# A change to a kernel

A Trainium2 kernel in raw Bass. Each change is traced through the code before it is run; then its result is given, and at the end why.

## The inputs

From the reference program:

~~~python
D_MODEL = 1024
BATCH = 1
SEQ = 1024
DEPTH = 2
N_MIXERS = 3
POOL_WINDOWS = (2, 4, 8, 16)
POOL_GROUPS = len(POOL_WINDOWS)
POOL_GROUP_DIM = D_MODEL // POOL_GROUPS
SGU_CHUNK = 128
SGU_WIDTH = D_MODEL
SGU_HEAD_DIM = 128
SGU_HEADS = SGU_WIDTH // SGU_HEAD_DIM
MLA_HEADS = 16
MLA_Q_LORA = 256
MLA_KV_LORA = 128
MLA_NOPE = 128
MLA_ROPE = 64
MLA_V = 128
ROPE_THETA = 10000.0
Q_BLOCK = 128
D_FF = 4 * D_MODEL
RMS_EPS = 1e-6
LN_EPS = 1e-5
MAX_POS_OFFSET = 4096
N_POOL_LAYERS = len(range(0, DEPTH, N_MIXERS))
N_SGU_LAYERS = len(range(1, DEPTH, N_MIXERS))
N_MLA_LAYERS = len(range(2, DEPTH, N_MIXERS))
DEPTH_2 = 1
GRID_W = 64
HEAD_DIM = 64
D_MIX = D_MODEL
A_HEADS = 8
A_KV_HEADS = 2
B_HEADS = 8
A_WIDTH = A_HEADS * HEAD_DIM
A_KV_WIDTH = A_KV_HEADS * HEAD_DIM
B_WIDTH = B_HEADS * HEAD_DIM
SPLITS = (A_WIDTH, A_KV_WIDTH, A_KV_WIDTH, A_WIDTH, B_WIDTH, B_WIDTH, B_WIDTH, B_WIDTH)
D_IN = sum(SPLITS)
AXIS_DIM = HEAD_DIM // 2
ROPE_PAIRS = AXIS_DIM // 2
def setup_inputs(seed=0):
    out = dict(first_inputs(seed))
    for name, value in second_inputs(seed + 1).items():
        if name != "x":
            out[name + "_2"] = value
    return out
def setup_inputs(seed=0):
    import zlib
    import numpy as np
    out = dict(_drawn_inputs(seed))
    spreads = {}
    factors = {'sgu_ln_g': 4.222,
     'sgu_ln_b': 8.0,
     'sgu_b_s': 2.808,
     'norm_gain_2': 8.0,
     'q_norm_a_2': 8.0,
     'k_norm_a_2': 8.0,
     'na_rpb_2': 35.89,
     'final_norm_gain_2': 7.776}
    for name, (base, spread) in spreads.items():
        noise = np.random.default_rng([zlib.crc32(name.encode()), seed]).standard_normal(out[name].shape)
        drawn = base * np.exp(spread * noise) if base else spread * noise
        out[name] = __import__('jax').numpy.asarray(drawn.astype(out[name].dtype))
    for name, factor in factors.items():
        out[name] = (out[name] * factor).astype(out[name].dtype)
    return out
~~~

## The kernel

This version passes the check below. Parts that the changes do not touch are left out, as marked.

~~~python
import concourse.bass as bass
import numpy as np
from concourse import mybir
F32 = mybir.dt.float32
F32R = mybir.dt.float32r
ALU = mybir.AluOpType
ACT = mybir.ActivationFunctionType
AX_X = mybir.AxisListType.X
P = 128
S = 1024
D = 1024
KT = D // P
NH = 2
H = S // NH
F = 4 * D
UC = 256
UNIT = KT * UC
CHUNKS = F // UC
FT = UC // P
MODS = 6 * KT
# ... lines 21 to 50 left out
STEPS = ("start opening prepare ahead split weights_lo ada mods norm pool up down values normalise_v spatial gates mix "
         "resplit spill project scale_x rotation heads v_a silu plain vals attend_start attend attend_end "
         "finish").split()
class Tally:
    def __init__(self):
        self.n = dict.fromkeys("u w c uc un a d t h b q s st n sp ada mod x g o ol r v v2 vg".split(), 0)
# ... lines 57 to 88 left out
def build(nc, x_in, cols_in, const_in, ada_w, pool_w, sgu_in, sgu_ws, sgu_bs, sgu_out, w1, w2,
# ... lines 90 to 104 left out
    mod = sb("mod", [P, 2, MODS])
# ... lines 106 to 210 left out
    def tile(order, i):
        return (i // KT, i % KT) if order == "down" else (i % 4 // 2, 2 * (i // 4) + i % 2)
    def sums(order, hf):
        return SUM if order == "down" or hf == 0 else SUM2
    def adds(order, i):
        return sum(1 <= tile(order, n)[1] < KT - 1 for n in range(i + 1))
    def complete(order, hf):
        return KT * (hf + 1) if order == "down" else 14 + 2 * hf
    def pooled_tile(n):
        return KT - 2 - n // 2 * 2 + n % 2
    def mod_columns(cc):
        return Dn[:, 0, cc * KT:cc * KT + KT] if cc < 2 else A[:, 0, cc * KT:cc * KT + KT]
    def row_bank(cc, h):
        return PS_ALL[0:1, (2, 4, 0)[cc] + h, :]
# ... lines 225 to 233 left out
    d_ready, d_free = sem("d_ready"), sem("d_free")
# ... lines 235 to 249 left out
    ada_half, ada_sum, mod_done = sem("ada_half"), sem("ada_sum"), sem("mod_done")
# ... lines 251 to 275 left out
    def src_in(w, c):
        return w.rearrange("(k p) n -> p k n", p=P)[:, :, bass.ds(c * UC, UC)]
    def src_values(c, kh):
        return sgu_in.rearrange("(k p) n -> p k n", p=P)[:, 4 * kh:4 * kh + 4, D + c * H:D + (c + 1) * H]
    def src_w2(l, c):
        return w2[l].rearrange("(q p) n -> p q n", p=P)[:, bass.ds(c * FT, FT), :]
    def src_ada(l, cc, q):
        return ada_w[l].rearrange("(k p) n -> p k n", p=P)[:, 2 * q:2 * q + 2, bass.ds(cc * D, D)]
# ... lines 284 to 288 left out
        return [(w, before)] if before else []
    def banks(n):
        tiles = (n + P - 1) // P
        return [(0, 0, tiles // 2), (1, tiles // 2, tiles - tiles // 2)]
    def probs_t(x, u, kind, k, m):
        k += neighbourhood(u % QT)[0] // 2 if kind == "B" else 0
        return x[:, (u // 4) % 2, k:k + m, (u % 4) * P:(u % 4 + 1) * P]
    def key_tiles(kind, g):
        return range(KT) if kind == "A" else range(2 * (g % 2), 2 * (g % 2) + 6)
    def width(kind, u):
        return S if kind == "A" else neighbourhood(u % QT)[1] * GRID
    def nothing(T, *_):
        pass
    def walk(eng, parts):
        do = {**dict.fromkeys(STEPS, nothing), **parts}
        T = Tally()
        def ada(l, cc, q):
            do["ada"](T, l, cc, q)
            T.add(u=1, ada=1)
        def mods(l, cc):
            do["mods"](T, l, cc)
            T.add(mod=1)
        def split(src, kind=None):
            do["split"](T, src)
            if kind != "down":
                do["weights_lo"](T, T.n["u"], T.n["w"], 0, 2)
            T.add(u=1, w=1)
            T.n["uc"], T.n["un"] = T.n["un"], T.n["u"]
        def stores(kind, *args):
            n, dmas = {"heads": lambda what, j, nf: (2 * nf, 2 if what == "q" else 8), "plain": lambda *_: (4, 2),
                       "vals": lambda head, at, n: (QT, 4 if n == P else 2)}[kind](*args)
            for i in range(n):
                T.stored[(T.n["o"] + i) % SLOTS] += dmas
        def step(kind, nxt, counts, *args):
            if nxt is not None:
                split(nxt, kind)
            else:
                T.n["uc"] = T.n["un"]
            do[kind](T, *args)
            if "o" in counts:
                stores(kind, *args)
            T.add(c=1, **counts)
        def norm(which, order="down"):
            do["norm"](T, which, order)
            count_norm(which == 4)
            T.add(b=16, h=16, g=1)
        A4 = dict(a=4, t=4, h=4)
        D16 = dict(d=16)
        def count_norm(dual=False):
            T.add(q=2 * KT, s=0 if dual else 12, st=2 * KT if dual else 4, n=2)
        do["start"](T)
        do["opening"](T)
        T.add(q=KT)
        do["pool"](T)
        T.add(u=21, ada=8, mod=4, w=2, c=1, b=16, g=1, d=16)
        T.n["un"] = T.n["u"]
        def mlp(l, ada_passes):
            def up(par, nxt, first=False):
                step("up", nxt, A4, par, first)
            def down(par, nxt, ahead=4):
                step("down", nxt, D16, mod[:, l, 5 * KT:6 * KT], par, ahead)
            def passes(first, count, with_ada):
                def body(i):
                    for half_pass in range(2):
                        c = 2 * (i + first) + half_pass
                        if with_ada:
                            ada(1, i, 2 * half_pass)
                            ada(1, i, 2 * half_pass + 1)
                        up(1 - half_pass, src_w2(l, c))
                        down(half_pass, src_in(w1[l], c + 2))
                    if with_ada:
                        mods(1, i)
                per = dict(u=4, uc=4, un=4, w=4, c=4, a=8, d=32, t=8, h=8)
                if with_ada:
                    per.update(u=8, uc=8, un=8, ada=4, mod=1)
                T.loop(eng, count, per, body)
            split(src_in(w1[l], 1))
            if ada_passes:
                for q in range(4):
                    ada(0, 5, q)
# ... lines 369 to 378 stand in the diff
        mlp(0, 6)
        step("down", src_values(0, 0), D16, mod[:, 0, 5 * KT:6 * KT], 1, 0, 2)
        do["spill"](T)
        T.add(sp=1)
        norm(2)
        split(src_values(0, 1))
        do["values"](T, 0, range(1))
        T.add(a=1)
        split(src_values(1, 0))
        do["values"](T, 0, range(1, 8))
        T.add(a=7)
        split(src_values(1, 1))
        do["values"](T, 1, range(5))
        T.add(a=5)
        split(src_in(sgu_in, 0))
        do["values"](T, 1, range(5, 8))
        T.add(a=3, c=4)
        do["spatial"](T)
        def mix(j):
            do["mix"](T, j)
            T.add(d=4)
        do["normalise_v"](T)
        for j in range(4):
            do["prepare"](T, j)
            T.add(h=4)
            step("gates", src_in(sgu_in, j + 1) if j < 3 else src_in(sgu_out, 0), dict(a=4), j)
            mix(j)
        do["resplit"](T)
        T.add(h=2 * KT)
        for j in range(4):
            step("project", src_in(sgu_out, j + 1) if j < 3 else src_in(w1[1], 0), dict(d=4),
                 j, mod[:, 1, 2 * KT:3 * KT], j == 0, 3)
        norm(3, "project")
        do["rotation"](T)
        mlp(1, 0)
        step("down", src_in(w_in2, 0), D16, mod[:, 1, 5 * KT:6 * KT], 1, 0, 4)
        do["spill"](T)
        T.add(sp=1)
        norm(4)
        ahead = [src_in(w_in2, c) for c in range(1, 13)] + [src_in(w_out2, c) for c in range(4)] + [LOADED] * 2
        for T.lead in range(2):
            do["ahead"](T, ahead[T.lead])
        T.lead = 2
        def nxt(j):
            return ahead[j + T.lead]
        for j in range(2):
            step("heads", nxt(j), dict(a=4, o=4, ol=4, r=4), "q", j, FT)
        step("heads", nxt(2), dict(a=2, o=2, ol=2, r=2), "k", 0, 1)
        T.add(c=-1)
        do["v_a"](T)
        T.add(a=2)
        do["vals"](T, 0, P, P)
        stores("vals", 0, P, P)
        T.add(c=1, d=8, o=8, ol=8)
        for j in (3, 4):
            step("silu", nxt(j), dict(a=4), j - 3)
        for j in (5, 6):
            step("plain", nxt(j), dict(d=4, o=4, ol=4), "q", 8 + 4 * (j - 5))
        for j in (7, 8):
            step("plain", nxt(j), dict(d=4, o=4, ol=4), "k", 4 + 4 * (j - 7))
        for j in (9, 10):
            step("vals", nxt(j), dict(d=8, o=8, ol=8), 4 + 4 * (j - 9), 0, UC)
        for j in (11, 12):
            step("silu", nxt(j) if j < 12 else None, dict(a=4), 2 + j - 11)
        do["attend_start"](T)
        for kind in "AB":
            def pair(i, first=False, last=False, kind=kind):
                do["attend"](T, kind, i, ("A" if kind == "B" else None) if first else kind, last)
                T.add(v=PAIR, v2=2 * PAIR, vg=4)
            pair(0, first=True)
            T.loop(eng, 2, dict(v=PAIR, v2=2 * PAIR, vg=4), lambda i: pair(i + 1))
            pair(3, last=True)
        do["attend_end"](T)
        split(nxt(12))
        do["resplit"](T)
        T.add(h=2 * KT)
        for j in range(4):
            step("project", nxt(13 + j) if j < 3 else None, dict(d=4), j, ones[:, 0:KT], j == 0, 5)
        do["scale_x"](T)
        count_norm()
        T.add(x=2 * KT)
# ... lines 460 to 462 left out
    def load_head(eng, T, kind, i, e, what, ahead=0):
# ... lines 464 to 489 left out
    with block:
        @block.sync
        def _(sync):
# ... lines 493 to 505 left out
            def pool(T):
                for u in range(21):
                    if u == 8:
                        sync.dma_start(PW[:].rearrange("p (a n) -> p a n", a=KT), src_pool).then_inc(pool_w_loaded, 16)
                    src = src_in(w1[0], 0) if u == 20 else src_ada(0, u // 4, u % 4)
# ... lines 511 to 520 left out
            def spatial(T):
                sync.wait_ge(mod_done, T("mod"))
# ... lines 523 to 607 left out
            def rotation(T):
                sync.wait_ge(d_free, T("d"))
                sync.wait_ge(mod_done, T("mod"))
# ... lines 611 to 618 left out
            walk(sync, dict(start=start, ahead=load, ada=lambda T, l, cc, q: load(T, src_ada(l, cc, q)),
# ... lines 620 to 623 left out
        def _(pool):
# ... lines 625 to 636 left out
            def add_squares(T, order, i):
# ... lines 638 to 645 left out
                else:
                    reach(pool, stat_done, T("st", 2 * hf if order == "down" else 0))
                first = SQ[:, (i - 1) % 2, :] if k == 1 else acc_sum[:]
                nc.gpsimd.tensor_tensor(acc_sum[:], first, SQ[:, i % 2, :], ALU.add).then_inc(sum_done, 1)
            def constant_term():
# ... lines 651 to 656 left out
                pool.wait_ge(mod_done, 1)
                nc.gpsimd.tensor_tensor(shift[:].rearrange("p (g d) -> p g d", d=2),
                                        mod[:, 0, 0:KT].rearrange("p (g d) -> p g d", d=2),
# ... lines 660 to 673 left out
            def down(T, gate, par, ahead, then=None):
                if then not in (None, 4):
                    for i in range(2 * KT):
                        add_squares(T, "down", i)
# ... lines 678 to 754 left out
            walk(pool, dict(start=start, opening=opening, pool=pool_step, down=down,
# ... lines 756 to 758 left out
        def _(act):
# ... lines 760 to 793 left out
            def norm_hi(T, which, n):
                hf, k = n // KT, n % KT
                shift = 0.0 if which == 4 else mod[:, which // 2, (which % 2) * 3 * KT + k:(which % 2) * 3 * KT + k + 1]
                act.wait_ge(tb_ready, T("b", n + 1))
                nc.scalar.activation(Hhi[:, k, half(hf)], NB[:, n % 4, :], ACT.Identity, bias=shift).then_inc(hi_done, 1)
            def completed(T, order, i, at, then):
                act.wait_ge(d_free, at)
                square(T, order, i, then == 4, 6 if then == 1 else 0)
                if order == "down":
# ... lines 803 to 820 left out
            def copy_row(cc):
                act.wait_ge(row_ready, cc + 1)
                act.wait_ge(unit_done, 4 * cc + 4)
                for h in range(2):
                    nc.scalar.activation((rows[0:1, cc, half(h)] if cc < 2 else row2[0:1, 0, half(h)]),
                                         row_bank(cc, h), ACT.Copy).then_inc(row_copied, 1)
# ... lines 827 to 831 left out
            def pool(T):
# ... lines 833 to 842 left out
                act.wait_ge(mod_done, 2)
# ... lines 844 to 851 left out
            def norm(T, which, order):
# ... lines 853 to 857 left out
                for n in range(3 if order == "down" else 0, 2 * KT):
                    norm_hi(T, which, n)
            def down(T, gate, par, ahead, then=None):
                if then is not None:
                    for i in range(2 * KT):
                        completed(T, "down", i, T("d", i + 1), then)
# ... lines 864 to 870 left out
            def up(T, par, first):
                for hf in range(NH):
                    for f in range(FT):
                        i = hf * FT + f
                        act.wait_ge(a_ready, T("a", i + 1))
                        if first and i == 0:
                            act.wait_ge(lo_done, T("h"))
                        reach(act, ta_ready, T("t", i - 1))
                        nc.scalar.activation(TB[:, i % 2, :], up_bank(i, first), ACT.Relu).then_inc(a_free, 1)
                        act.wait_ge(a_free, T("a", i + 1))
                        act.wait_ge(lo_done, T("h", i - 1))
                        nc.scalar.activation(TA[:, i % 2, :], TB[:, i % 2, :], ACT.Square).then_inc(ta_ready, 1)
                        act.wait_ge(ta_ready, T("t", i + 1))
                        nc.scalar.activation(Mhi[:, par, f, half(hf)], TA[:, i % 2, :], ACT.Copy).then_inc(hi_done, 1)
# ... lines 885 to 966 left out
                    nc.scalar.activation(VF[:, hf, :], A[:, hf, :], ACT.Copy).then_inc(a_free, 1)
            def vals(T, head, at, n):
                for i in range(QT):
                    slot = slot_for(T, i)
                    act.wait_ge(d_ready, T("d", i + 1))
                    nc.scalar.activation(OH[:, slot, 0:n], Dn[:, i % 4, 0:n], ACT.Copy).then_inc(out_hi, 1)
            def silu(T, j):
                for i in range(4):
                    hf, f = i // 2, i % 2
                    act.wait_ge(a_ready, T("a", i + 1))
                    act.wait_ge(out_lo, T.n["r"])
                    nc.scalar.activation(X[:, j * FT + f, half(hf)], A[:, i % 2, :], ACT.Silu).then_inc(a_free, 1)
            def exp(T, u, kind, n):
                act.wait_ge(max_done, T("v", u + 1))
                reach(act, t_ready, T("v2", 2 * u - 2))
                scores = SB_[:, 2 * (u % 2):2 * (u % 2) + 2, :].rearrange("p b n -> p (b n)")[:, 0:n]
                if kind == "B":
                    scores = SC[:, u % 2, 0:n]
                nc.scalar.activation(PE_[:, u % 2, 0:n], scores, ACT.Exp, bias=neg_max[:, u % 4:u % 4 + 1],
                                     accum_out=den[:, u % 4:u % 4 + 1]).then_inc(exp_done, 1)
            def probs_hi(T, u, kind):
                for g, first, m in banks(width(kind, u)):
                    act.wait_ge(t_ready, T("v2", 2 * u + g + 1))
                    if u % 4 == 0:
                        reach(act, o_ready, T("vg", u // 4 - 1))
                    nc.scalar.activation(probs_t(PTh, u, kind, first, m), TP[:, g, 0:m * P]
                                         .rearrange("p (k q) -> p k q", q=P), ACT.Copy).then_inc(th_done, 1)
            def lower_half(T, g):
                act.wait_ge(o_ready, T("vg", g + 1))
                reach(act, os_done, T("vg", g - 1))
                nc.scalar.activation(OT[0:HD, g % 2, :], OB[HD:P, g % 2, :], ACT.Copy).then_inc(ot_done, 1)
            def attend(T, kind, i, before, last):
                for u in range(PAIR):
                    for w, k in lagged(u, 8, kind, before):
                        if w % 4 == 3:
                            lower_half(T, w // 4)
                    for w, k in lagged(u, 3, kind, before):
                        probs_hi(T, w, k)
                    for w, k in lagged(u, 1, kind, before):
                        exp(T, w, k, width(k, w))
            def attend_end(T):
                probs_hi(T, -3, "B")
                exp(T, -1, "B", width("B", -1))
                for u in (-2, -1):
                    probs_hi(T, u, "B")
                lower_half(T, -2)
                lower_half(T, -1)
            walk(act, dict(start=start, prepare=prepare, v_a=v_a, split=split, opening=opening,
                           norm=norm, pool=pool, up=up, down=down, values=values, gates=gates,
                           normalise_v=normalise_v, resplit=resplit, project=project, scale_x=scale_x, heads=heads,
                           vals=vals, silu=silu, plain=plain, attend=attend, attend_end=attend_end))
        @block.vector
        def _(dve):
            own = [0]
            def chained(instruction):
                own[0] += 1
                instruction.then_inc(dve_own, 1)
                dve.wait_ge(dve_own, own[0])
            def start(T):
                dve.wait_ge(c_ready, 1)
            def ada(T, l, cc, q, into=None):
                s = T.n["u"] % STAGES
                total = acc if into is None else into
                if q == 0 and into is None:
                    reach(dve, ada_sum, T("mod"))
                dve.wait_ge(stage_in[s], T.fill() * 16)
                reach(dve, unit_done, T("u"))
                if q == 0:
                    nc.vector.tensor_scalar(out=total[:], in0=stage[:, s, 0:D], scalar1=c_act[:, 0:1], scalar2=None,
                                            op0=ALU.mult).then_inc(ada_half, 1)
                else:
                    nc.vector.scalar_tensor_tensor(out=total[:], in0=stage[:, s, 0:D], scalar=c_act[:, 2 * q:2 * q + 1],
                                                   in1=total[:], op0=ALU.mult, op1=ALU.add).then_inc(ada_half, 1)
                dve.wait_ge(ada_half, T("ada", 1))
                nc.vector.scalar_tensor_tensor(out=total[:], in0=stage[:, s, D:2 * D],
                                               scalar=c_act[:, 2 * q + 1:2 * q + 2], in1=total[:], op0=ALU.mult,
                                               op1=ALU.add).then_inc(unit_done, 1)
            def mods(T, l, cc):
                dve.wait_ge(ada_sum, T("mod", 1))
                b = COLS[f"ada_b{l}"][0]
                sums_of = mod_columns(cc) if T.n["mod"] in (2, 3) else B6[:, 0:KT]
                nc.vector.tensor_tensor(mod[:, l, bass.ds(cc * KT, KT)], sums_of,
                                        cols[:, bass.ds(cc * KT + b, KT)], ALU.add).then_inc(mod_done, 1)
            def weights_lo(T, u, w, first, after):
                if first == 0:
                    dve.wait_ge(w_hi, T("w", 1 + w - T.n["w"]))
                at = slice(first * UNIT // 2, after * UNIT // 2)
                ins = nc.vector.tensor_tensor(Wlo[:, w % 2, at], stage[:, u % STAGES, at],
                                              Whi[:, w % 2, at].bitcast(F32), ALU.subtract)
                if after == 2:
                    ins.then_inc(unit_done, 1)
            def make_gain(T, which):
                if which == 4:
                    nc.vector.tensor_scalar(out=g_sq[:, :, 0], in0=col("final_g"), scalar1=0.0, scalar2=1.0,
                                            op0=ALU.mult, op1=ALU.add).then_inc(g_sq_ready, 1)
                    nc.vector.tensor_tensor(g_sq[:, :, 1], col("final_g"), col("final_g"),
                                            ALU.mult).then_inc(g_sq_ready, 1)
                    nc.vector.tensor_tensor(gain[:, 4, :], col("final_g"), col("gain2"), ALU.mult).then_inc(gain_ready, 1)
                    return
                l, sc = which // 2, (which % 2) * 3 * KT + KT
                dve.wait_ge(mod_done, T("mod"))
                nc.vector.scalar_tensor_tensor(out=gain[:, which, :], in0=mod[:, l, sc:sc + KT], scalar=1.0,
                                               in1=col(("mix_g", "mlp_g")[which % 2] + str(l)), op0=ALU.add,
                                               op1=ALU.mult).then_inc(gain_ready, 1)
            def invert(T, hf, dual=False):
                if dual:
                    dve.wait_ge(stat_done, T("st", complete("down", hf)))
                    reach(dve, std_ready, T("n", hf))
                    dve.wait_ge(std1_ready, hf + 1)
                    nc.vector.tensor_scalar(out=both[:], in0=pair_of(hf, 0), scalar1=EPS, scalar2=None,
                                            op0=ALU.mult).then_inc(dve_own, 1)
                    own[0] += 1
                    dve.wait_ge(dve_own, own[0])
                    nc.vector.tensor_tensor(both[:], both[:], pair_of(hf, 1), ALU.add) \
                        .then_inc(both_ready, 1)
                dve.wait_ge(std_ready, T("n", hf + 1))
                reach(dve, rstd_ready, T("n", hf))
                nc.vector.reciprocal(rstd[:], std[:]).then_inc(rstd_own, 1)
            def opening(T):
                dve.wait_ge(const_loaded, 16)
                for hf in range(NH):
                    dve.wait_ge(x_std, hf + 1)
                    nc.vector.reciprocal(std1[:, hf, :], std1[:, hf, :]).then_inc(x_rstd, 1)
            def normed(n):
                k = pooled_tile(n)
                for hf, bank in enumerate((B7, B6)):
                    dve.wait_ge(x_spread, hf + 1)
                    if n >= 2:
                        reach(dve, po_ready, n - 1)
                    nc.vector.scalar_tensor_tensor(out=PH[:, n % 2, PAD + hf * H:PAD + (hf + 1) * H],
                                                   in0=X[:, k, half(hf)], scalar=0.5 if k < 2 else 1.0, in1=bank,
                                                   op0=ALU.mult, op1=ALU.mult).then_inc(tb_ready, 1)
            def pooled_pair(n):
                k, x = pooled_tile(n), PH[:, n % 2]
                dve.wait_ge(tb_ready, 2 * n + 2)
                nc.vector.tensor_tensor(PO[:, k, 1:S], x[:, PAD:PAD + S - 1], x[:, PAD + 1:PAD + S], ALU.subtract)
                nc.vector.tensor_tensor(PO[:, k, 0:1], x[:, PAD:PAD + 1], x[:, PAD:PAD + 1],
                                        ALU.subtract).then_inc(po_ready, 1)
            def pooled(n):
                k = pooled_tile(n)
                group, last, reach_back = k // 2, PH[:, n % 2, :], 1
                dve.wait_ge(set_ready, 6)
                dve.wait_ge(tb_ready, 2 * n + 2)
                for j in range(group + 1):
                    chained(nc.vector.tensor_tensor(PS[:, j % 2, PAD:], last[:, PAD:],
                                                    last[:, PAD - reach_back:PAD + S - reach_back], ALU.add))
                    last, reach_back = PS[:, j % 2, :], 2 * reach_back
                chained(nc.vector.scalar_tensor_tensor(out=PO[:, k, :], in0=last[:, PAD:],
                                                       scalar=1.0 / WINDOWS[group], in1=PH[:, n % 2, PAD:],
                                                       op0=ALU.mult, op1=ALU.subtract))
                chained(nc.vector.tensor_tensor(PF[:], last[:, PAD:PAD + 16],
                                                con("invc")[:, group * 16:(group + 1) * 16], ALU.mult))
                nc.vector.tensor_tensor(PO[:, k, 0:16], PF[:], PH[:, n % 2, PAD:PAD + 16],
                                        ALU.subtract).then_inc(po_ready, 1)
            def first_mods(count, *columns):
                dve.wait_ge(ada_sum, count)
                for cc in columns:
                    at = slice(cc * KT, (cc + 1) * KT)
                    ins = nc.vector.tensor_tensor(mod[:, 0, at], mod_columns(cc), col("ada_b0")[:, at], ALU.add)
                ins.then_inc(mod_done, 1)
            def pool(T):
                for n in range(6):
                    normed(n)
                    pooled(n)
                    if n == 4:
                        first_mods(1, 0, 1)
                        T.add(mod=1)
                        make_gain(T, 0)
                        T.add(mod=-1)
# ... lines 1136 to 1143 left out
                dve.wait_ge(mod_done, 2)
                chained(nc.vector.tensor_tensor(pg[:], mod[:, 0, 2 * KT:3 * KT], col("pool_scale"), ALU.mult))
# ... lines 1146 to 1156 left out
                T.add(mod=2)
                mods(T, 0, 3)
                add_pooled(3)
                T.add(mod=1)
                mods(T, 0, 4)
                T.add(u=-20, ada=-8, mod=-3)
# ... lines 1163 to 1182 left out
            def norm_lo(T, which, n):
                hf, k = n // KT, n % KT
                shift = 0.0 if which == 4 else mod[:, which // 2, (which % 2) * 3 * KT + k:(which % 2) * 3 * KT + k + 1]
# ... lines 1186 to 1198 left out
            def norm(T, which, order):
                begun = 3 if order == "down" else 0
# ... lines 1201 to 1210 left out
            def up(T, par, first):
                for hf in range(NH):
                    for f in range(FT):
                        split_lo(T, hf * FT + f, Mlo[:, par, f, half(hf)], Mhi[:, par, f, half(hf)])
# ... lines 1215 to 1228 left out
            def down(T, gate, par, ahead, then=None):
                add_to_x(T, gate, then, split_at=(4, 6))
# ... lines 1231 to 1449 left out
            walk(dve, dict(start=start, prepare=prepare, ada=ada, mods=mods, weights_lo=weights_lo,
                           opening=opening, norm=norm, pool=pool, up=up, down=down, values=values,
# ... lines 1452 to 1454 left out
        def _(pe):
# ... lines 1456 to 1465 left out
            def ada(T, l, cc, q):
                pass
            def mods(T, l, cc, total=None):
                pe.wait_ge(unit_done, T("u"))
                reach(pe, mod_done, T("mod"))
                sums_of = mod_columns(cc) if T.n["mod"] in (2, 3) else B6[:, 0:KT]
# ... lines 1472 to 1489 left out
            def both_stats(T, i):
                hf, k = tile("down", i)
# ... lines 1492 to 1504 left out
            def completed(T, i, then):
                if i == 2:
                    reach(pe, mod_done, T("mod"))
# ... lines 1508 to 1510 left out
                elif i == 9:
                    first_seven(T, "down", 0)
                elif i == 10:
                    eighth(T, "down", 0)
# ... lines 1515 to 1517 left out
            def ada_rows(u):
                cc, q = u // 4, u % 4
# ... lines 1520 to 1524 left out
                for k in range(2):
                    for h in range(2):
                        ins = nc.tensor.matmul(row_bank(cc, h), c_act[:, 2 * q + k:2 * q + k + 1],
# ... lines 1528 to 1532 left out
            def turn_rows(cc):
                pe.wait_ge(row_copied, 2 * cc + 2)
                row = rows[0:1, cc] if cc < 2 else row2[0:1, 0]
                for j in range(KT):
                    ins = nc.tensor.matmul(mod_columns(cc)[:, j:j + 1], row[:, j * P:(j + 1) * P], ones[0:1, 0:1],
# ... lines 1538 to 1570 left out
            def pool_group(T, j):
                g = 3 - j
                for i in range(4):
# ... lines 1574 to 1581 left out
                    if n == 13:
                        T.add(u=20, mod=3)
                        mods(T, 0, 4, acc2)
                        T.add(u=-20, mod=-3)
# ... lines 1586 to 1590 left out
            def pool(T):
# ... lines 1592 to 1594 left out
                pe.wait_ge(mod_done, 1)
# ... lines 1596 to 1598 left out
                T.add(u=16, mod=2)
                mods(T, 0, 3)
                T.add(u=-16, mod=-2)
                pool_group(T, 2)
                pool_group(T, 3)
            def up(T, par, first=False):
                pe.wait_ge(unit_done, T("uc"))
                for hf in range(NH):
                    if first:
                        for k in range(KT):
                            pe.wait_ge(lo_done, T("h", hf * KT + k + 1 - 2 * KT))
                            for f in range(FT):
                                tile_of_up(T, hf, f, k, True)
                        continue
                    for f in range(FT):
                        reach(pe, a_free, T("a", hf * FT + f - A_BANKS + 1))
                        for k in range(KT):
                            tile_of_up(T, hf, f, k, False)
# ... lines 1617 to 1621 left out
            def down(T, gate, par, ahead, then=None):
                pe.wait_ge(unit_done, T("uc"))
                for hf in range(NH):
                    for k in range(KT):
                        i = hf * KT + k
                        reach(pe, d_free, T("d", i - D_BANKS + 1))
                        for f in range(FT):
                            if i == 0:
                                pe.wait_ge(lo_done, T("h", -ahead))
                            ins = product(Dn[:, i % D_BANKS, :], weights(T, f * D + k * P),
                                          (Mhi[:, par, f, half(hf)], Mlo[:, par, f, half(hf)]), f == 0, f == FT - 1)
                        ins.then_inc(d_ready, 1)
                        if then is not None:
                            completed(T, i, then)
# ... lines 1636 to 1845 left out
            walk(pe, dict(start=start, v_a=v_a, ada=ada, mods=mods, opening=opening, norm=norm,
                          pool=pool, up=up, down=down, spatial=spatial, values=values, gates=up, mix=mix,
                          project=project, scale_x=scale_x, heads=heads, vals=vals,
                          silu=lambda T, j: up(T, 0), plain=plain, attend_start=attend_start,
# ... lines 1850 to 1882 left out
def kernel(**inputs):
# ... lines 1884 to 1887 left out
    arrays = {
# ... lines 1889 to 1900 left out
        "w1": g["mlp_w1"],
# ... lines 1902 to 1915 left out
~~~

## The check

Each version is built for the chip and then run in the instruction-level simulator with its race detector on. The run must end, and the outputs must be finite and agree with the reference within bounds. A version can fail by a data race, a semaphore race, a deadlock, NaN or inf, wrong values, a read of memory that it has not written, or a refusal by the build. The simulator fills memory that was never written with NaN and refuses most reads of bytes that still belong to an earlier tile.

## Change 1, to the kernel above

~~~diff
--- before.py
+++ after.py
@@ -369,10 +369,14 @@
             do["up"](T, 0, True)
             T.add(c=1, **A4)
             if ada_passes:
-                T.n["un"] = T.n["u"]
+                up(1, src_w2(l, 0))
                 mods(0, 5)
-                passes(0, ada_passes, True)
-            passes(ada_passes, CHUNKS // 2 - 1 - ada_passes, False)
+                down(0, src_in(w1[l], 2))
+                up(0, src_w2(l, 1))
+                down(1, src_in(w1[l], 3))
+                passes(1, ada_passes, True)
+            else:
+                passes(0, CHUNKS // 2 - 1, False)
             up(1, src_w2(l, CHUNKS - 2))
             down(0, src_w2(l, CHUNKS - 1))
         norm(1, "project")
~~~

### Trace

1. Inventory of the single hunk.
 - `T.n["un"] = T.n["u"]` is removed. It touched the target of the PE wait on `unit_done`.
 - `up(1, src_w2(l, 0))` now precedes `mods(0, 5)`. This touches Whi/Wlo, A, Mhi/Mlo parity 1, B6 and `mod[:, 0, 40:48]`.
 - `down(0)`, `up(0)` and `down(1)` are peeled by hand after `mods(0, 5)`.
 - `passes(0, 6, True)` plus `passes(6, 1, False)` becomes `passes(1, 6, True)`. The else arm is `passes(0, 7, False)`.

2. Are all chunks still covered? `CHUNKS` is 4096/256 = 16. The peeled steps take w2 chunks 0 and 1 and fetch w1 chunks 2 and 3. In `passes(1, 6, True)`, c = 2*(i+1)+half_pass:
 - i=0 gives c=2,3 and fetches w1 4,5.
 - i=3 gives 8,9.
 - i=5 gives 12,13 and fetches w1 14,15.
 The tail then fetches w2 14 and 15. `ada(1, i, ...)` still sees i=0..5. Parities run up 1, down 0, up 0, down 1, as in the body. For l=1 the else arm runs seven plain passes, as before. Coverage is complete.

3. Does removing `un = u` let PE read unfinished weights? Let u be U before `split(src_in(w1[l], 1))`. That split leaves un=U+1, and four ada units bring u to U+5. The split in `up(1)` sets uc=U+1, un=U+6. `pe.wait_ge(unit_done, T("uc"))` waits for U+1, which is exactly the `weights_lo` of w1 chunk 1. The old target, U+5, also covered ada units that this product does not read. The wait is sufficient.

4. Are the loop counters steady? At loop entry the last split was in `down(1)`, so un=u and uc=u-1. One body adds four ada units and four splits, ending with un=u and uc=u-1, each 8 higher. That agrees with `per.update(u=8, uc=8, un=8, ...)`.

5. Can the moved `mods` deadlock? PE waits for `unit_done` at u=U+6, which includes w2 chunk 0. The slot for that chunk held w1 chunk 0, used by the first up, already issued on PE. DVE performs that `weights_lo` before its own `up(1)` work. Nothing printed makes it wait for `mods`. The next q=0 ada is in the loop, after `mods(0, 5)`, so `acc` is not overwritten early. The split's left-out lines cannot be checked further.

6. Who reads `mod[:, 0, 40:48]`, and how soon? `mods` on DVE writes it with `.then_inc(mod_done, 1)`. The following step passes `mod[:, l, 5 * KT:6 * KT]` as gate, and DVE runs `add_to_x(T, gate, then, split_at=(4, 6))`. Is there an instruction between them? `step` calls `split(nxt, kind)`, and `if kind != "down"` skips `weights_lo` there; `split_at` suggests it is done among the tiles of `add_to_x`. So the first gated tile may directly follow the write on the same queue.

7. Does a wait order them? VectorE: DVE Perf Modes in the Trainium skill says the drain does not make a same-engine read after write safe, and that a [P,1] scalar operand written by the preceding op is read stale. The kernel respects this in `make_gain`, with `dve.wait_ge(mod_done, T("mod"))`. The PE `down` gives `d_ready` after three kinds of wait:
 - `unit_done` at uc=U+6, whose DVE increment now precedes `mods`;
 - `lo_done` at `T("h", -4)`, the first up's halves, also earlier than `mods`;
 - `d_free` of earlier tiles, for tile 0 older work.
 None follows completion of `mods(0, 5)`. PE's own `mods` reaches only `mod_done` at the previous count.

8. How was this closed before? Previously DVE ran `mods`, then `weights_lo` for w2 chunk 0 inside `up(1)`, incrementing `unit_done`. PE `down(0)` waited for that unit before `d_ready`. The chain from a later in-order DVE completion through PE back to DVE covered the write. The new order puts that increment before `mods`, so the chain is gone.

9. Could an unseen line close it? The body of `add_to_x` is left out, so a `mod_done` wait there cannot be excluded. The printed `down` bodies hold none on DVE. ScalarE's and GpSimd's shares of `down` are also partly left out.

10. B6 for the moved sum: the four-tile first up now lies further back, and `up(1)` with `first` false waits on `a_free`. The body of `up_bank` is not printed. The order of PE write and DVE read stays `ada_sum`.

11. Weighing: coverage, parity, counts and progress hold. The gate columns written by `mods(0, 5)` and read by the very next DVE step have no printed wait between them. The forecast is a data race on `mod[:, 0, 40:48]`, tempered by the unseen `add_to_x`.

Verdict before the run: it fails with a data race (chance of passing: 27 in 100).

### Result

The version failed with a data race.

~~~text
RaceCondition: Single-core race (core 0)
READ(mod_55) without proper synchronization with prior op WRITE(mod_55) which is DVE instruction #152, but this READ is only synchronized with DVE instructions through #149.
Prior Instruction I-4929 : DVE TensorTensor wait:S[ada_sum]>=5 out=[dt.float32@mod_55_set+40:[[96, 128], [1, 8]]] in=[dt.float32@banks_set+3072:[[4096, 128], [1, 8]], dt.float32@cols_49_set+48:[[186, 128], [1, 8]]] op=AluOpType.add  update:S[mod_done]++1
Current Instruction I-4932 : DVE TensorScalarPtr wait:S[d_free]>=1 out=[dt.float32@X_63_set:[[8192, 128], [1, 512]]] in=[dt.float32@banks_set+1024:[[4096, 128], [1, 512]], dt.float32@mod_55_set+40:[[96, 128], [1, 1]], dt.float32@X_63_set:[[8192, 128], [1, 512]]] op0=AluOpType.mult reverse0=False op1=AluOpType.add reverse1=False apply_transpose=False is_tensor_scalar_addr=False is_scalar_tensor_tensor=True is_tensor_tensor_scan=False negate_second_output=False  update:S[d_free]++1
~~~

## Trying a fix

Steps 6 to 8 found it: I-4929 is the `mods(0, 5)` write at `mod_55_set+40`, DVE #152; I-4932 is the gated read, covered only through #149. The repair supplies a `mod_done` wait after the write in DVE `mods`, covering every later DVE reader.

~~~diff
--- before.py
+++ after.py
@@ -1052,4 +1052,5 @@
                 nc.vector.tensor_tensor(mod[:, l, bass.ds(cc * KT, KT)], sums_of,
                                         cols[:, bass.ds(cc * KT + b, KT)], ALU.add).then_inc(mod_done, 1)
+                dve.wait_ge(mod_done, T("mod", 1))
             def weights_lo(T, u, w, first, after):
                 if first == 0:
~~~

After `mods(0, 5)`, `T("mod", 1)` is 5, the value its own increment brings `mod_done` to, so the gated read starts after the write completes. In `pool` the counts come to 3 and 4, and in the loop to 6 through 11. DVE waits only for an instruction it has already issued, so no new cycle arises. What remains is a hidden second fault over B6 or the left-out split lines; success is likely. Chance of passing: 86 in 100.

The patched version passed the check.

The run confirms the cause and the wait in DVE `mods`; the patched version was not run on a chip. The patch cures the fault and keeps the new order whole. It also waits at the other `mods` calls: in the loop the next DVE work is `ada` or `weights_lo`, which do not read `mod`, and before DVE first reads `mod[:, 1]` the wait for `mod_done` in `make_gain` covers these writes, so the wait is not needed there. By reading, a wait for `T("mod")` in DVE `down`, ahead of `add_to_x`, was another place; it was not run.

## Why change 1 failed

The rule comes from the VectorE page and the race detector: on VectorE a same-engine read after write needs a wait that follows the write's completion, or an explicit drain; the queue and the automatic DRAIN after each op do not supply it. Before the change two `ada` calls, with their `ada_half` waits on DVE, stood between write and reader, besides the `unit_done` relay of step 8.

On a chip (not run) the order is missing too. The page measured stale scalars only between consecutive ops with no semaphore between them. Here PE issues tile 0's products after its own `mods` work, and the gated read must wait for them, so delay would probably hide the race; that is timing, not an ordering.

The trace in hindsight. The forecast of a data race came true, for the right reason. Steps 6 to 8 decided it and hold.

Step 8 is incomplete: it leaves out the two `ada` calls named above.

Steps 6 and 9 rested on the left-out `add_to_x`. The failing run settles that it has no sufficient wait, and that its first tile reads the gate. Step 10 (B6) and step 5 (progress) rested partly on unseen lines; the patched version, which keeps the new order, raised no fault there in the simulator.

To carry over. When a reordering takes away what stood between a VectorE write and a VectorE read of the same bytes, look for a wait that covers the write's completion: on the write's own semaphore, on that of a later VectorE instruction, or on an increment that another engine relays back after one of these.
